# A change to a kernel

A Trainium2 kernel in raw Bass. Each change is traced through the code before it is run; then its result is given, and at the end why.

## The inputs

From the reference program:

~~~python
D_MODEL = 1024
BATCH = 1
SEQ = 512
DEPTH = 1
DEC_BATCH = 1
DEC_SEQ = 1024
PAST_LEN = 128
GRID_W = 64
N_Q_HEADS = 16
N_KV_HEADS = 4
HEAD_DIM = 64
Q_BLOCK = 128
ROPE_THETA = 10000.0
AXIS_DIM = HEAD_DIM // 2
Q_WIDTH = N_Q_HEADS * HEAD_DIM
KV_WIDTH = N_KV_HEADS * HEAD_DIM
SSM_WIDTH = 512
SSM_GROUP = 16
N_SSM_GROUPS = SSM_WIDTH // SSM_GROUP
SSM_STATE = 64
N_DIRECTIONS = 2
STEP_MIN = 1e-3
STEP_MAX = 1e-1
D_FF = 4 * D_MODEL
EPS = 1e-6
IN_WIDTH = Q_WIDTH + 2 * KV_WIDTH + SSM_WIDTH + 2 * D_MODEL
SPLIT_POINTS = (
    Q_WIDTH,
    Q_WIDTH + KV_WIDTH,
    Q_WIDTH + 2 * KV_WIDTH,
    Q_WIDTH + 2 * KV_WIDTH + SSM_WIDTH,
    Q_WIDTH + 2 * KV_WIDTH + SSM_WIDTH + D_MODEL,
)
kernel_name = "hybrid_gated_s5_axial_gqa_encoder"
_drawn_inputs = setup_inputs
def setup_inputs(seed: int = 0) -> dict:
    key = jax.random.key(seed)
    ks = jax.random.split(key, 24)
    f32 = jnp.float32
    def normal(k, shape, scale):
        return jax.random.normal(k, shape, f32) * scale
    n_idx = jnp.arange(SSM_STATE, dtype=f32)
    lam_shape = (DEPTH, N_DIRECTIONS, N_SSM_GROUPS, SSM_STATE)
    return {
        "x_prompt": jax.random.normal(ks[0], (BATCH, SEQ, D_MODEL), f32),
        "x_sample": jax.random.normal(ks[1], (DEC_BATCH, DEC_SEQ, D_MODEL), f32),
        "norm_mix": 1.0 + normal(ks[2], (DEPTH, D_MODEL), 0.02),
        "w_in": normal(ks[3], (DEPTH, D_MODEL, IN_WIDTH), D_MODEL ** -0.5),
        "q_norm": 1.0 + normal(ks[4], (DEPTH, HEAD_DIM), 0.02),
        "k_norm": 1.0 + normal(ks[5], (DEPTH, HEAD_DIM), 0.02),
        "w_attn_proj": normal(ks[6], (DEPTH, Q_WIDTH, D_MODEL), Q_WIDTH ** -0.5),
        "ssm_lambda_re": -0.5 + normal(ks[7], lam_shape, 0.01),
        "ssm_lambda_im": math.pi * n_idx + normal(ks[8], lam_shape, 0.01),
        "ssm_log_step": jax.random.uniform(ks[9], (DEPTH, N_DIRECTIONS, N_SSM_GROUPS), f32,
                                           math.log(STEP_MIN), math.log(STEP_MAX)),
        "ssm_b_re": normal(ks[10], (DEPTH, N_DIRECTIONS, N_SSM_GROUPS, SSM_STATE, SSM_GROUP), SSM_GROUP ** -0.5),
        "ssm_b_im": normal(ks[11], (DEPTH, N_DIRECTIONS, N_SSM_GROUPS, SSM_STATE, SSM_GROUP), SSM_GROUP ** -0.5),
        "ssm_c_re": normal(ks[12], (DEPTH, N_DIRECTIONS, N_SSM_GROUPS, SSM_GROUP, SSM_STATE), SSM_STATE ** -0.5),
        "ssm_c_im": normal(ks[13], (DEPTH, N_DIRECTIONS, N_SSM_GROUPS, SSM_GROUP, SSM_STATE), SSM_STATE ** -0.5),
        "ssm_d": normal(ks[14], (DEPTH, SSM_WIDTH), 1.0),
        "w_glu_a": normal(ks[15], (DEPTH, SSM_WIDTH, D_MODEL), SSM_WIDTH ** -0.5),
        "w_glu_b": normal(ks[16], (DEPTH, SSM_WIDTH, D_MODEL), SSM_WIDTH ** -0.5),
        "w_out": normal(ks[17], (DEPTH, D_MODEL, D_MODEL), D_MODEL ** -0.5),
        "norm_mlp": 1.0 + normal(ks[18], (DEPTH, D_MODEL), 0.02),
        "w_ff1": normal(ks[19], (DEPTH, D_MODEL, D_FF), D_MODEL ** -0.5),
        "w_ff2": normal(ks[20], (DEPTH, D_FF, D_MODEL), D_FF ** -0.5),
    }
def setup_inputs(seed=0):
    import zlib
    import numpy as np
    out = dict(_drawn_inputs(seed))
    spreads = {}
    factors = {'norm_mix': 8.0, 'q_norm': 8.0, 'k_norm': 8.0, 'ssm_lambda_re': 8.0, 'norm_mlp': 3.251}
    for name, (base, spread) in spreads.items():
        noise = np.random.default_rng([zlib.crc32(name.encode()), seed]).standard_normal(out[name].shape)
        drawn = base * np.exp(spread * noise) if base else spread * noise
        out[name] = __import__('jax').numpy.asarray(drawn.astype(out[name].dtype))
    for name, factor in factors.items():
        out[name] = (out[name] * factor).astype(out[name].dtype)
    return out
~~~

## The kernel

This version passes the check below. Parts that the changes do not touch are left out, as marked.

~~~python
import math
from contextlib import ExitStack
import numpy as np
import concourse.bass as bass
from concourse import mybir
ALU = mybir.AluOpType
ACT = mybir.ActivationFunctionType
AX = mybir.AxisListType
F32 = mybir.dt.float32
F32R = mybir.dt.float32r
P = 128
D_MODEL = 1024
D_FF = 4096
HEAD = 64
NQ, NKV = 16, 4
LEN_A, LEN_B = 512, 1024
TOK = LEN_A + LEN_B
BLK = 512
NBLK = TOK // BLK
KD = D_MODEL // P
# ... lines 21 to 26 left out
Q_T, K_T, V_T, U_T, GA_T, GS_T = 0, 8, 10, 12, 16, 24
PROJ_T = 32
def f32(ap):
    return ap.bitcast(F32)
# ... lines 31 to 37 left out
QK_T = V_T
# ... lines 39 to 46 left out
class Stores:
    def __init__(self, nc, ctx):
        sem = lambda name: ctx.enter_context(nc.semaphore(name))
        self.u_v = [sem(f"stored_u_v{s}") for s in range(2)]
        self.gates = [sem(f"stored_gates{c}") for c in range(NBLK)]
        self.y = sem("stored_y")
# ... lines 53 to 59 stand in the diff
        sem = lambda name: ctx.enter_context(nc.semaphore(name))
        half = KD * BLK
        block = self.block = [sb(f"block{c}", [P, 2 * half], F32R) for c in range(NBLK)]
# ... lines 63 to 68 left out
        first, second = f32(self.k1[:, 0, LEN_A:TOK]), f32(block[2])
        self.v_raw = [[t_of[:, t * n:(t + 1) * n] for t in range(2)] for t_of, n in ((first, LEN_A), (second, LEN_B))]
        self.nmax = [st.stage[1][:, 16 * s:16 * s + BLK // P].bitcast(F32R) for s in range(NKV)]
# ... lines 72 to 82 left out
    def load_first_keys(self, sp, roped, n, tok, h0, h1):
        for rows in (0, HEAD):
            sp.dma_start(f32(self.k1[rows:rows + HEAD, h0:h1, tok]),
                         roped[0, NQ + h0:NQ + h1, :, tok].rearrange("h d n -> d h n")
                         ).then_inc(self.k_first_in[n], 16)
    def load_low_keys(self, sp, roped, n, tok, h0, h1):
        sp.dma_start(f32(self.k2[0:HEAD, h0:h1, tok]),
# ... lines 90 to 100 left out
    def load_q(self, sp, roped, kv, head, blk):
        tok = bass.ds(blk * BLK, BLK)
        hi, lo = roped[0][head][:, tok], roped[1][head][:, tok]
        sp.dma_start(f32(self.q1[kv][0:HEAD]), hi).then_inc(self.q_in[kv], 16)
        sp.dma_start(f32(self.q1[kv][HEAD:P]), lo).then_inc(self.q_in[kv], 16)
        sp.dma_start(f32(self.q2[kv][0:HEAD]), hi).then_inc(self.q_in[kv], 16)
    def place_max(self, sp, u, s):
        sp.wait_ge(self.max_found, 4 * u + (2 + BLK // P))
        sp.dma_start(f32(self.q2[s][HEAD:HEAD + 1]).rearrange("o (p j) -> o p j", p=P),
# ... lines 110 to 112 left out
class Ahead:
    N_MIX = 6
    def __init__(self, nc, ctx, mid):
        sb = lambda name, shape, dt=F32: ctx.enter_context(nc.sbuf_tensor(name, shape, dt))
        sem = lambda name: ctx.enter_context(nc.semaphore(name))
        self.v = [sb(f"a_va{i}", [P, LEN_A // P, NKV, P], F32R) for i in range(2)]
        self.y_hi, self.y_lo = (t[:].rearrange("p k h d -> p k (h d)") for t in self.v)
        halves = lambda b: [b[:, i * KD * BLK:(i + 1) * KD * BLK].rearrange("p (k n) -> p k n", k=KD) for i in range(2)]
        self.a_hi, self.a_lo = halves(mid.block[0]), halves(mid.block[1])
        self.h_hi, self.h_lo = halves(mid.block[2])
# ... lines 123 to 128 stand in the diff
        self.mixlo_ready = sem("t_mixlo_ready")
        self.whi_ready = sem("t_whi_ready")
        self.wlo_ready = sem("t_wlo_ready")
# ... lines 132 to 140 left out
    def high(self, act, c, k):
        _, hi, lo = self.chunk(c)
        act.wait_ge(self.first_in, 16 * self.N_MIX)
        half = act.activation(hi[:, k], f32(lo[:, k]), ACT.Copy)
        if k == 1:
            half.then_inc(self.mixhi_ready, 1)
    def low(self, dve, c, k):
        _, hi, lo = self.chunk(c)
        dve.wait_ge(self.mixhi_ready, c + 1)
        half = dve.tensor_tensor(lo[:, k], f32(lo[:, k]), f32(hi[:, k]), ALU.subtract)
        if k == 1:
            half.then_inc(self.mixlo_ready, 1)
def store_outputs(sp, mix_y, y, b_groups, done, chunk_toks=range(CHUNK)):
# ... lines 154 to 158 left out
class Shared:
    def __init__(self, nc, ctx, mid):
        sb = lambda name, shape, dt=F32: ctx.enter_context(nc.sbuf_tensor(name, shape, dt))
        self.x_hi, self.x_lo, self.ident = mid.x_hi, mid.x_lo, mid.ident
        self.rs = sb("x_rs", [P, TOK])
# ... lines 164 to 182 left out
def project(nc, st, sh, x_t, w_in, gain, ones_d, qk_gain, head_mean_d, tables_d, lam_d, step_d, b_d, c_d, d_d,
            sign_d, ident_d, proj, roped):
    with ExitStack() as ctx:
# ... lines 186 to 198 stand in the diff
        slots = [sh.slot[b][:].rearrange("p (k n) -> p k n", k=KD) for b in range(2)]
# ... lines 200 to 206 stand in the diff
        sign = sb("s_sign", [P, 1])
        half_pi = sb("s_half_pi", [P, 1])
        z = sb("s_z", [P, 2, G])
# ... lines 210 to 217 left out
        bb_in = qn[:].rearrange("p s (g c) -> p s g c", g=G)
        tb = [sw[:, i].rearrange("p (g c) -> p g c", g=G) for i in range(2)]
        acc = ctx.enter_context(nc.psum_tensor("p1_acc", [P, 6, BLK], F32))
        mean = ctx.enter_context(nc.psum_tensor("p1_mean", [P, 2, BLK], F32))
        MEAN_BANK = (0, 1, 1)
        gain_in, ones_in = sem("p1_gain_in"), sem("p1_ones_in")
        rope_in = sem("p1_rope_in")
        x_in = [[sem(f"p1_x_in{b}_{j}") for j in range(4)] for b in range(NBLK)]
# ... lines 226 to 236 left out
        wlo_ready = sem("p1_wlo_ready")
        summed = sem("p1_summed")
# ... lines 239 to 244 stand in the diff
        qn_ready = sem("p1_qn_ready")
        sw_ready = sem("p1_sw_ready")
        cos_ready = sem("p1_cos_ready")
        sin_ready = sem("p1_sin_ready")
        sum_ready = sem("p1_sum_ready")
# ... lines 250 to 253 left out
        dve_turn = st.turn
# ... lines 255 to 262 left out
        QK_PAIRS = QK_T // 2
        PAIRS_ = GA_T // 2
        NQK = NBLK * QK_T
        cols = lambda b: slice(b * BLK, (b + 1) * BLK)
        def all_pairs(eng, pair):
            pair(0, False, True)
            pair(1, True, True)
            with eng.Fori(2, QK_PAIRS) as i:
                pair(i, True, True)
            pair(QK_PAIRS, True, False)
            with eng.Fori(QK_PAIRS + 1, PAIRS_) as i:
                pair(i, False, False)
        def is_first(i):
            return isinstance(i, int) and i == 0
        MEAN_LAG, ROPE_LAG, LO_LAG = 2, 3, 4
        def means_due(i, r):
            if is_first(i):
                return (0, 1) if r == 5 else ()
            if isinstance(i, int) and i == 1 and r < 2:
                return (2 * r - 4, 2 * r - 3)
            return (r - MEAN_LAG,)
        ACT_SQ = 5
# ... lines 285 to 291 left out
        with nc.Block() as block:
            @block.sync
            def _(sp):
# ... lines 295 to 311 left out
                load_w(1, 1)
                for j in range(4):
                    load_late(j)
# ... lines 315 to 321 stand in the diff
                wait_read(1, KD)
                sp.dma_start(table, tables_d).then_inc(rope_in, 16)
                sp.wait_ge(wlo_ready, 2)
# ... lines 325 to 327 left out
                def place(i, k):
                    t = k + 6 if k < 0 else k
                    head = 4 * i + (2 * (t // NBLK) - (4 if k < 0 else 0))
                    return bass.ds(head * HEAD, P), cols(t % NBLK)
                rows_of = lambda l: roped[l].rearrange("h d n -> (h d) n")
                def pair(i, behind, own):
                    for r in range(6):
                        if r % NBLK == 0 and not is_first(i):
                            s = r // NBLK
                            sp.wait_ge(wlo_ready, 2 * i + (s + 1))
                            load_w(2 * i + (s + 2), s)
                        k = r - ROPE_LAG
# ... lines 340 to 344 left out
                        if has(i, k, behind, own):
                            sp.wait_ge(lo_ready, 6 * i + (k + 1))
                            rows, tok = place(i, k)
                            sp.dma_start(rows_of(1)[rows, tok], f32(r_lo[:, k % 2])).then_inc(lo_out[k % 2], 16)
                    if behind and not own:
                        sp.dma_start(bb_in, b_d).then_inc(b_in, 16)
                    for s in range(2) if not own else ():
                        sp.wait_ge(evicted, 6 * i + (6 + 3 * s + 3))
                        sp.dma_start(proj[2 * i + s], stage[s][:]).then_inc(stored[s], 16)
                all_pairs(sp, pair)
                for s in range(2):
                    sp.wait_ge(hi_out[s], 16 * (NQK // 2))
                    sp.wait_ge(lo_out[s], 16 * (NQK // 2))
# ... lines 358 to 360 left out
            def _(act):
# ... lines 362 to 365 left out
                def high(s, count):
                    act.wait_ge(w_in_s[s], count)
                    act.activation(w_hi[s][:], w_raw[s][:], ACT.Copy).then_inc(whi_ready, 1)
# ... lines 369 to 372 left out
                def square(b, k):
                    if k == 0:
                        if b == 2:
                            act.wait_ge(x_mean, 1)
                        act.activation(sq_sum[:, b % 2], x_tile(b, k), ACT.Square).then_inc(act_sq, 1)
# ... lines 378 to 380 left out
                    act.activation(squares[k - 1], x_tile(b, k), ACT.Square).then_inc(act_sq, 1)
                high(0, 16)
                for b in range(NBLK):
# ... lines 384 to 393 left out
                for b in range(NBLK):
                    act.wait_ge(x_mean, b + 1)
                    act.activation(rs[:, cols(b)], mean[:, MEAN_BANK[b]], ACT.Ln,
                                   bias=eps[:, 0:1]).then_inc(ln_done, 1)
                    act.wait_ge(ln_done, b + 1)
                    act.activation(rs[:, cols(b)], rs[:, cols(b)],
# ... lines 400 to 405 stand in the diff
                        act.activation(sh.ratio[:], z[:, 0], ACT.Exp, scale=float(CHUNK)).then_inc(polar_ready, 1)
                        act.activation(unit[:, 0, 1], ang[:, 0], ACT.Sin).then_inc(polar_ready, 1)
                        act.activation(unit[:, 0, 0], ang[:, 1], ACT.Sin, scale=-1.0,
                                       bias=half_pi[:, 0:1]).then_inc(polar_ready, 1)
                    for r in range(6):
                        if r in (2, 5):
                            act.wait_ge(summed, 6 * i + (r + 1))
# ... lines 413 to 422 stand in the diff
                            if not first or k >= 2:
                                act.wait_ge(qn_ready, 6 * i + (k - 1))
                            act.activation(head_rs[:, k % 2], mean[:, k % 2], ACT.Ln,
# ... lines 426 to 429 left out
                        k = r - ROPE_LAG
                        if has(i, k, behind, own):
                            act.wait_ge(sum_ready, 6 * i + (k + 1))
                            if not first or k >= 2:
                                act.wait_ge(hi_out[k % 2], 48 * i + 16 * (k // 2))
                            act.activation(r_hi[:, k % 2], qn[:, k % 2], ACT.Copy).then_inc(hi_ready, 1)
                    if first:
# ... lines 437 to 440 left out
            def _(pool):
                steps = 0
                for b in range(NBLK):
# ... lines 444 to 446 left out
                    for k in range(ACT_SQ, KD):
                        pool.wait_ge(x_in[b][k // 2], 16 if b < 2 else 32)
                        first = k == ACT_SQ
                        pool.tensor_tensor(total if first else pool_tmp, x_tile(b, k), x_tile(b, k),
# ... lines 451 to 453 left out
                        if not first:
                            pool.tensor_tensor(total, total, pool_tmp, ALU.add).then_inc(pool_sq, 1)
# ... lines 456 to 466 stand in the diff
                    ins.then_inc(g_done, 1)
                    pool.wait_ge(g_done, n_link[0])
                def tt(out, a, b, op):
                    link(pool.tensor_tensor(out, a, b, op))
                def cmul(out, a, b, t):
# ... lines 472 to 475 left out
                    tt(out[0], t[0], t[1], ALU.subtract)
# ... lines 477 to 499 left out
                for j in range(4):
# ... lines 501 to 505 left out
                    tt(re[:, :, n:2 * n], re[:, :, n:2 * n], c, ALU.subtract)
# ... lines 507 to 509 left out
                tt(T4[0], lb[0], one[0], ALU.subtract)
# ... lines 511 to 537 left out
            def _(dve):
# ... lines 539 to 541 left out
                def low(s, count):
                    dve.wait_ge(whi_ready, count)
                    dve.tensor_tensor(w_lo[s][:], w_raw[s][:], f32(w_hi[s][:]),
                                      ALU.subtract).then_inc(wlo_ready, 1)
                dve.wait_ge(gain_in, 16)
                def split(b, k):
                    dve.wait_ge(xhi_ready, b * KD + k + 1)
                    dve.scalar_tensor_tensor(x_lo[b][:, k], x_tile(b, k), g[:, k:k + 1],
                                             f32(x_hi[b][:, k]), ALU.mult,
                                             ALU.subtract).then_inc(xlo_ready, 1)
                def add_square(b, k):
# ... lines 553 to 555 left out
                    dve.tensor_tensor(sq_sum[:, b % 2], sq_sum[:, b % 2], squares[k - 1],
                                      ALU.add).then_inc(act_added, 1)
                low(0, 1)
                for b in range(NBLK):
# ... lines 560 to 563 left out
                for b in range(NBLK):
                    for k in range(1, ACT_SQ):
                        add_square(b, k)
                dve.wait_ge(rope_in, 48)
                def low_half(i, k):
# ... lines 569 to 572 left out
                    dve.tensor_tensor(r_lo[:, k % 2], qn[:, k % 2], f32(r_hi[:, k % 2]),
                                      ALU.subtract).then_inc(lo_ready, 1)
                def rope(i, k, kind):
                    n, s, tok = 6 * i, k % 2, cols(k % 3)
                    early = is_first(i) and k < 2
                    dve.wait_ge(hrs_ready, n + (k + 1))
                    if not early:
                        dve.wait_ge(lo_ready, n + (k - 1))
                    dve.scalar_tensor_tensor(qn[:, s], stage[k % 6 // 3][:, tok], head_gain[:, kind:kind + 1],
                                             head_rs[:, s], ALU.mult, ALU.mult).then_inc(qn_ready, 1)
                    dve.wait_ge(qn_ready, n + (k + 1))
                    alone(dve, dve_turn)
                    dve.stream_shuffle(sw[:, s], qn[:, s], SWAP).then_inc(sw_ready, 1)
                    dve.wait_ge(sw_ready, n + (k + 1))
                    dve.tensor_tensor(qn[:, s], qn[:, s], table[:, 0, tok], ALU.mult).then_inc(cos_ready, 1)
                def rope_sum(i, k):
                    n, s = 6 * i, k % 2
                    dve.wait_ge(cos_ready, n + (k + 1))
                    dve.wait_ge(sin_ready, n + (k + 1))
                    dve.tensor_tensor(qn[:, s], qn[:, s], sw[:, s], ALU.add).then_inc(sum_ready, 1)
                def pair(i, behind, own, kinds=(0, 0)):
                    first = is_first(i)
                    for r in range(6):
                        s, b = divmod(r, NBLK)
                        dve.wait_ge(summed, 6 * i + (r + 1))
                        if b == 0 and not own and not (isinstance(i, int) and i == QK_PAIRS):
                            dve.wait_ge(stored[s], 16 * i - 16 * QK_PAIRS)
                        if first and r == 0:
                            dve.wait_ge(rs_ready, NBLK)
                        dve.tensor_tensor(stage[s][:, cols(b)], acc[:, r], rs[:, cols(b)],
                                          ALU.mult).then_inc(evicted, 1)
                        if first and r == 2:
                            low(s, 2 * i + (s + 3))
                        k = r - ROPE_LAG
# ... lines 607 to 612 left out
                        if b == 2 and not (first and r == 2):
# ... lines 614 to 638 left out
                with dve.Fori(2, K_T // 2) as i:
                    pair(i, True, True)
                pair(K_T // 2, True, True, (0, 1))
                pair(QK_PAIRS, True, False, (1, 1))
                with dve.Fori(QK_PAIRS + 1, PAIRS_) as i:
                    pair(i, False, False)
            @block.tensor
            def _(pe):
                def x_means(b):
# ... lines 648 to 651 left out
                    pe.wait_ge(act_added, ACT_ADDS * (b + 1))
                    pe.wait_ge(pool_sq, POOL_STEPS * (b + 1))
                    pe.matmul(mean[:, MEAN_BANK[b]], ones[:], sq_sum[:, b % 2], start=True, stop=False)
# ... lines 655 to 666 stand in the diff
                    for r in range(6):
                        s, b = divmod(r, NBLK)
                        if b == 0:
# ... lines 670 to 672 left out
                        for k in range(KD):
                            if first and s == 0:
# ... lines 675 to 678 left out
                        if first and r == 3:
                            x_means(0)
                            x_means(1)
                        if first and r == 4:
                            x_means(2)
# ... lines 684 to 690 stand in the diff
    with ExitStack() as ctx:
        sb = lambda name, shape, dt=F32: ctx.enter_context(nc.sbuf_tensor(name, shape, dt))
        sem = lambda name: ctx.enter_context(nc.semaphore(name))
# ... lines 694 to 711 left out
        u = [groups(st.stage[1][:, i * N:(i + 1) * N]) for i in range(2)]
        rot = [rot_even[:], st.stage[0][:].rearrange("p (x g k) -> p x g k", x=2, g=BATCH)]
# ... lines 714 to 725 left out
        y_out = st.y
# ... lines 727 to 750 left out
        cols = lambda c: slice(c * BLK, (c + 1) * BLK)
# ... lines 752 to 766 left out
        with nc.Block() as block:
            @block.sync
            def _(sp):
# ... lines 770 to 783 left out
                for s in range(2):
                    sp.wait_ge(st.u_v[s], 16 * (GA_T - QK_T) // 2)
                load_u(Batch(None, 0))
                def batch(b, first, last):
                    def store_gate(r):
                        sp.wait_ge(evicted, b.times(GB, r + 3))
                        sp.dma_start(proj[b.times(2, GA_T + r // NBLK)][:, cols(r % NBLK)],
                                     gate[:, r % 2]).then_inc(stored[r % NBLK], 16)
# ... lines 792 to 827 left out
            def _(act):
# ... lines 829 to 837 left out
                def decays(b):
                    act.wait_ge(in_ready, b.times(1, 1))
                    for rows, k0 in ((slice(0, 64), 1), (slice(64, 128), 0)):
                        for k1, n in ((k0, CH_A - 1), (CH_A + k0, CH_B - 1)):
                            act.activation(decay[rows, :, k1:k1 + n],
                                           ratio_b[rows].unsqueeze(2).broadcast_to([64, BATCH, n]),
                                           ACT.Copy).then_inc(decay_ready, 1)
                def batch(b, first, last):
                    def evict(r):
                        act.wait_ge(summed, b.times(GB, r + 1))
                        act.wait_ge(stored[(r - 2) % NBLK], b.times(32, 16 * ((r + 1) // NBLK) + 16))
                        act.activation(gate[:, r % 2], ps[:, G_BANK + r % 2], ACT.Copy).then_inc(evicted, 1)
                    def high(s):
                        act.wait_ge(w_in_s[s], b.times(16, 16))
                        act.activation(w_hi[s][:], w_raw[s][:], ACT.Copy).then_inc(whi_ready, 1)
# ... lines 853 to 855 left out
                    for i in range(2):
                        act.wait_ge(t_done, b.times(2, i + 1))
                        act.activation(in_w[:, i], ps[:, S_BANK + i].rearrange("p (g c) -> p g c", g=BATCH),
                                       ACT.Copy).then_inc(t_read, 1)
# ... lines 860 to 874 left out
            def _(pool):
# ... lines 876 to 902 left out
                def batch(b, first, last):
                    def low(s):
                        pool.wait_ge(whi_ready, b.times(2, s + 3))
                        pool.tensor_tensor(w_lo[s][:], w_raw[s][:], f32(w_hi[s][:]),
                                           ALU.subtract).then_inc(wlo_ready, 1)
# ... lines 908 to 916 left out
                pool.memset(f32(mid.k2[HEAD:HEAD + 1]), 1.0).then_inc(mid.ones_set, 1)
            @block.vector
            def _(dve):
# ... lines 920 to 930 left out
                def parameters(b):
# ... lines 932 to 955 left out
                    dve.scalar_tensor_tensor(out_w[:, 1], wide[0], -1.0, wide[1], ALU.mult,
                                             ALU.subtract).then_inc(out_ready, 1)
# ... lines 958 to 998 left out
                for s in range(2):
                    dve.wait_ge(st.u_v[s], 16 * (GA_T - QK_T) // 2)
# ... lines 1001 to 1092 left out
def attention(nc, st, mid, fore, ps, roped, mix_y, mix, mix_t, w_tail):
    with ExitStack() as ctx:
        sb = lambda name, shape, dt=F32: ctx.enter_context(nc.sbuf_tensor(name, shape, dt))
        sem = lambda name: ctx.enter_context(nc.semaphore(name))
        k1, k2, q1, q2, nmax = mid.k1, mid.k2, mid.q1, mid.q2, mid.nmax
        v1, v2 = ([fore.v[i], sb(f"a_v{i + 1}", [P, LEN_B // P, NKV, P], F32R)] for i in range(2))
        p32 = [sb(f"a_p32{s}", [P, BLK]) for s in range(QKP)]
# ... lines 1100 to 1106 stand in the diff
        v_turned = mid.v_turned
        q_in, nmax_in, max_mm, max_found = mid.q_in, mid.nmax_in, mid.max_mm, mid.max_found
        stored = st.attention
# ... lines 1110 to 1127 left out
        def for_iterations(eng, sq, body):
            body(0, False)
            with eng.Fori(1, sq.iters - 1) as it:
# ... lines 1131 to 1133 left out
        def due(sq, off, it, kv, kt):
            d, at = divmod(off, sq.n)
            if at != kt or (isinstance(it, int) and it == 0 and kv - 1 - d < 0):
# ... lines 1137 to 1147 left out
        def v_part(table, sq, it, kv, kt):
            return table.get((kv, kt)) if sq is A and isinstance(it, int) and it == 0 else None
        def v_place(t, i):
            c, half = divmod(i, 2)
            return t[min(c, 1)][:, max(4 * c - 4, 0):max(4 * c - 4, 0) + 4, 2 * half:2 * half + 2, 0:HEAD]
# ... lines 1153 to 1162 left out
        with nc.Block() as block:
            @block.sync
            def _(sp):
# ... lines 1166 to 1180 left out
                def last_stage(g, kv):
                    if g == 0 and kv == 0:
                        sp.wait_ge(pv_done, QKP + B.s0)
                        sp.wait_ge(v_turned, 6)
                        sp.wait_ge(st.y, 16 * 2 * CHUNK * (GROUPS // BATCH) + 16)
# ... lines 1186 to 1189 left out
                for sq in SEQS:
                    n_blk = sq.iters // 4
                    for bi in range(n_blk):
                        blk = sq.blk0 + bi
                        def iteration(g, first_g, last_g):
                            it = g + 4 * bi
                            last = last_g and bi == n_blk - 1
# ... lines 1197 to 1225 left out
            def _(pool):
                for t, value in ((v1[0], 1.0), (v2[0], 0.0), (v1[1], 1.0)):
                    pool.memset(f32(t[:, :, :, HEAD:P]), value).then_inc(ones_set, 1)
                pool.sem_inc(plo_pool, 3)
                pool.sem_inc(fore.wlo_ready, 2)
                def four_steps(i):
                    for s, phi_done, n in ((0, phi_dve, 1), (2, phi_dve, 2), (3, phi_act, 2)):
                        pool.wait_ge(phi_done, 2 * i + n)
                        pool.wait_ge(pv_done, QKP * i + (s + 1))
                        pool.tensor_tensor(p_lo[s][:], p32[s][:], f32(p_hi[s][:]),
                                           ALU.subtract).then_inc(plo_pool, 1)
# ... lines 1237 to 1239 left out
                pool.wait_ge(fore.whi_ready, 1)
# ... lines 1241 to 1245 left out
                low.then_inc(fore.wlo_ready, 1)
# ... lines 1247 to 1249 left out
            def _(act):
                act.preload_act_table_set(LN_EXP)
                act.sem_inc(exp_done, 2)
                def split_v(i):
                    act.wait_ge(v_turned, i + 1)
                    act.activation(v_place(v1, i), v_from(i), ACT.Copy).then_inc(v1_ready, 1)
                def ln_sums(u, s):
                    act.wait_ge(normed, u + 1)
                    act.activation(den[s][:], ps[HEAD:P, O_BANK + s], ACT.Ln).then_inc(ln_done, 1)
# ... lines 1259 to 1263 left out
                for sq in SEQS:
                    def iteration(it, last):
                        for kv in range(NKV):
                            for kt in range(sq.n):
# ... lines 1268 to 1270 left out
                                act.activation(p32[kt % QKP][:], ps[:, ST_BANK + kt % 2], ACT.Exp,
                                               scale=HEAD ** -0.5).then_inc(exp_done, 1)
                                if kt % 2:
                                    act.wait_ge(exp_done, step + 3)
                                    act.wait_ge(pv_done, step + 1)
                                    act.activation(p_hi[kt % QKP][:], p32[kt % QKP][:],
                                                   ACT.Copy).then_inc(phi_act, 1)
# ... lines 1278 to 1280 left out
                                if sq is B and isinstance(it, int) and it == 0 and (kv, kt) in W_HIGH:
                                    n = W_HIGH[kv, kt]
                                    part = slice(4 * n, 4 * n + 4)
                                    act.wait_ge(fore.w_in_s[0], 16)
                                    high = act.activation(fore.w_hi[0][:, part], fore.w_raw[0][:, part], ACT.Copy)
                                    if n == 1:
                                        high.then_inc(fore.whi_ready, 1)
                                if sq is B and last and (kv, kt) in HIGH:
                                    c, k = divmod(HIGH[kv, kt], 2)
                                    fore.high(act, c, k)
# ... lines 1291 to 1305 left out
            def _(dve):
# ... lines 1307 to 1316 left out
                def low_v(i):
                    dve.wait_ge(v1_ready, i + 1)
                    dve.tensor_tensor(v_place(v2, i), v_from(i), f32(v_place(v1, i)),
                                      ALU.subtract).then_inc(v2_ready, 1)
                for i in range(2):
                    low_v(i)
                dve.memset(f32(v2[1][:, :, :, HEAD:P]), 0.0).then_inc(ones_set, 1)
                def scale_out(u, s):
                    dve.wait_ge(rden_done, u + 1)
                    half = (u - s) * 8
                    dve.wait_ge(stored[s], half)
                    dve.tensor_tensor(o[s][:], ps[0:HEAD, O_BANK + s], den[s][:],
                                      ALU.mult).then_inc(normed, 1)
                for sq in SEQS:
                    def iteration(it, last):
                        for kv in range(NKV):
                            for kt in range(sq.n):
                                step = it * (4 * sq.n) + (sq.s0 + kv * sq.n + kt)
                                if kt % QKP == 2:
                                    dve.wait_ge(phi_act, 2 * four(sq, it, kv, kt) + 1)
                                    dve.wait_ge(pv_done, step)
                                    dve.tensor_tensor(p_lo[1][:], p32[1][:], f32(p_hi[1][:]),
                                                      ALU.subtract).then_inc(plo_dve, 1)
# ... lines 1340 to 1343 left out
                                if sq is B and last and (kv, kt) in LOW:
                                    c, k = divmod(LOW[kv, kt], 2)
                                    fore.low(dve, c, k)
# ... lines 1347 to 1352 left out
                                ahead = next_seq(sq, last, kv)
# ... lines 1354 to 1361 left out
            def _(pe):
# ... lines 1363 to 1374 left out
                def output(sq, unit, s, kt, step, quad):
# ... lines 1376 to 1379 left out
                    first, last = kt == 0, kt == sq.n - 1
                    pe.matmul(out, sq.v1[:, kt, s], p_hi[kt % QKP][:], start=first, stop=False)
                    pe.matmul(out, sq.v2[:, kt, s], p_hi[kt % QKP][:], start=False, stop=False)
                    pe.matmul(out, sq.v1[:, kt, s], p_lo[kt % QKP][:], start=False,
                              stop=last).then_inc(pv_done, 1)
# ... lines 1385 to 1435 left out
def tail(nc, st, fore, mix, proj, x_t, w_tail, gain, ones_d, y_t):
    with ExitStack() as ctx:
        sb = lambda name, shape, dt=F32: ctx.enter_context(nc.sbuf_tensor(name, shape, dt))
        sem = lambda name: ctx.enter_context(nc.semaphore(name))
# ... lines 1440 to 1450 left out
        rs = sb("t_rs", [P, BLK])
# ... lines 1452 to 1498 left out
        gates = proj[GA_T:GS_T + KD].rearrange("(t m) p n -> m p t n", t=2)
        with nc.Block() as block:
            @block.sync
            def _(sp):
# ... lines 1503 to 1508 left out
                for c in range(NBLK):
                    sp.wait_ge(st.gates[c], 16 * (2 * KD) + 16)
                for s in range(2):
                    sp.dma_start(g_raw[s][:], gates[s][:, :, 0:BLK]).then_inc(g_in[s], 16)
                sp.dma_start(gn[:], gain).then_inc(const_in, 16)
                sp.dma_start(ones[:], ones_d).then_inc(const_in, 16)
                def mix_chunk(b, c):
# ... lines 1516 to 1525 left out
                    else:
                        sp.dma_start(g_raw[s][:], gates[s][:, :, blk]).then_inc(g_in[s], 16)
                def one_block(b, more_blocks):
                    blk = bass.ds(b * BLK, BLK)
                    def merge_pair(i, more):
                        for s in range(2):
# ... lines 1532 to 1537 left out
                            if more:
                                sp.wait_ge(sg_ready, b * KD + m + 2)
                                alone(sp, sp_turn)
                                sp.dma_start(g_raw[s][:], gates[m + 2][:, :, blk]).then_inc(g_in[s], 16)
# ... lines 1542 to 1556 left out
                    if more_blocks:
                        for s in range(2):
                            sp.wait_ge(st.attention[s], 16 * (NQ * NBLK // 2))
# ... lines 1560 to 1567 left out
                sp.wait_ge(y_out, NBLK * KD * 16 + 16)
                for s in range(2):
                    sp.wait_ge(w_in_s[s], 16 * (NBLK * TAIL_T // 2 + 1))
            @block.gpsimd
            def _(pool):
                def low(i, s):
                    pool.wait_ge(whi_ready, 2 * i + (s + 1))
                    pool.wait_ge(w_in_s[s], 16 * i + 16)
                    pool.tensor_tensor(w_lo[s][:], w_raw[s][:], f32(w_hi[s][:]),
                                       ALU.subtract).then_inc(wlo_ready, 1)
# ... lines 1578 to 1582 left out
            def _(act):
# ... lines 1584 to 1587 left out
                def w_high(b, j, s):
                    act.wait_ge(w_in_s[s], b * (8 * TAIL_T) + (j - s) * 8 + 16)
                    act.wait_ge(summed, b * TAIL_T + j + 1)
                    act.activation(w_hi[s][:], w_raw[s][:], ACT.Copy).then_inc(whi_ready, 1)
# ... lines 1592 to 1597 left out
                def one_block(b, more_blocks):
                    act.preload_act_table(ACT.Sigmoid)
                    with act.Fori(0, KD // 2) as i:
                        for s in range(2):
# ... lines 1602 to 1612 left out
                            act.activation(a_hi[0][:, m], tc[s][:], ACT.Copy).then_inc(mhi_ready, 1)
                    act.preload_act_table_set(LN_EXP)
                    with act.Fori(0, KD // 2) as i:
                        for s in range(2):
# ... lines 1617 to 1624 left out
                            act.activation(sgb[s][:], x1[:, m], ACT.Square).then_inc(sq_ready, 1)
                    for kind, q, j0 in SECT:
                        def pair(i, first=False):
                            for s in range(2):
# ... lines 1629 to 1636 left out
                                if kind == "f1":
# ... lines 1638 to 1646 left out
                                    act.activation(a_hi[q % 2][:, 2 * i + s], tb[s][:],
                                                   ACT.Square).then_inc(ahi_ready, 1)
# ... lines 1649 to 1652 left out
                        elif more_blocks and (kind, q) in PREFETCH:
                            for i in range(PAIRS):
                                pair(i)
                                c = PREFETCH[kind, q] + i
                                if c < N_MIX:
                                    act.wait_ge(summed, b * TAIL_T + H_FREE + 2)
                                    act.wait_ge(mix_in[c % 2], b * 48 + (c // 2 + 1) * 16)
                                    act.activation(chunk(c)[1], g_raw[c % 2][:], ACT.Copy).then_inc(mixhi_ready, 1)
# ... lines 1661 to 1665 left out
            def _(dve):
# ... lines 1667 to 1672 left out
                def mix_low(b, c, src):
                    _, hi, lo = chunk(c)
                    dve.wait_ge(mixhi_ready, b * N_MIX + c + 1)
                    dve.tensor_tensor(lo, src, f32(hi), ALU.subtract).then_inc(mixlo_ready, 1)
# ... lines 1677 to 1680 left out
                def one_block(b, more_blocks):
                    x_rs = st.stage[0][:, bass.ds(b * BLK, BLK)]
                    with dve.Fori(0, KD // 2) as i:
                        for s in range(2):
# ... lines 1685 to 1702 left out
                            dve.tensor_tensor(a_lo[0][:, 2 * i + s], tc[s][:], f32(a_hi[0][:, 2 * i + s]),
                                              ALU.subtract).then_inc(mlo_ready, 1)
                    dve.memset(rs[:], 0.0).then_inc(sq_step, 1)
                    with dve.Fori(0, KD // 2) as i:
                        for s in range(2):
# ... lines 1708 to 1713 left out
                            dve.scalar_tensor_tensor(h_lo[:, m], x1[:, m], gn[:, bass.ds(m, 1)],
                                                     f32(h_hi[:, m]), ALU.mult,
                                                     ALU.subtract).then_inc(hlo_ready, 1)
                            dve.wait_ge(sq_ready, b * KD + m + 1)
                            dve.wait_ge(sq_step, b * (KD + 1) + m + 3)
                            dve.tensor_tensor(rs[:], rs[:], sgb[s][:], ALU.add).then_inc(sq_step, 1)
                    for kind, q, j0 in SECT:
                        def pair(i):
                            for s in range(2):
                                n = 2 * i + s
                                f = b * (4 * QUART) + 2 * i + (QUART * q + s)
                                if kind == "f1":
# ... lines 1726 to 1729 left out
                                    dve.tensor_tensor(tb[s][:], ta[s][:], rs[:], ALU.mult).then_inc(t_ready, 1)
# ... lines 1731 to 1736 left out
                                    dve.tensor_tensor(a_lo[q % 2][:, n], tc[s][:], f32(a_hi[q % 2][:, n]),
                                                      ALU.subtract).then_inc(alo_ready, 1)
# ... lines 1739 to 1755 left out
            def _(pe):
# ... lines 1757 to 1768 left out
                def mean_square(b):
                    pe.wait_ge(const_in, 32)
                    pe.wait_ge(sq_step, (b + 1) * (KD + 1) + 2)
                    pe.matmul(ps[:, MEAN], ones[:], rs[:], start=True, stop=True).then_inc(mean_done, 1)
# ... lines 1773 to 1816 left out
def encoder_layer(nc, ap, y_t):
# ... lines 1818 to 1821 left out
    with ExitStack() as sems:
        st = Stores(nc, sems)
        mids = sems.enter_context(ExitStack())
        bank_use = sems.enter_context(ExitStack())
# ... lines 1826 to 1833 left out
        fore = Ahead(nc, mids, mid)
# ... lines 1835 to 1902 left out
~~~

## The check

Each version is built for the chip and then run in the instruction-level simulator with its race detector on. The run must end, and the outputs must be finite and agree with the reference within bounds. A version can fail by a data race, a semaphore race, a deadlock, NaN or inf, wrong values, a read of memory that it has not written, or a refusal by the build. The simulator fills memory that was never written with NaN and refuses most reads of bytes that still belong to an earlier tile. The race detector takes semaphore waits and drains, with what follows from them, as order. Queue order serves between TensorE's matmuls and transposes, except in the row-tile case below; on another engine it does not order a compute instruction's write after an earlier compute instruction's read, whatever the distance. It also counts as data races, when nothing orders them, two engines on one PSUM bank and 32-partition quadrant, reads included; two matmuls from different row tiles of one tiling mode into one bank and quadrant; and two Pool instructions in which different Q7 cores both read or both write the same 16 partitions, the cores being counted from each operand's start partition. A wait on an engine's compute instruction covers its earlier compute instructions. Most reads of SBUF or PSUM bytes last written under another tensor's name are refused, padding included.

## Change 1, to the kernel above

~~~diff
--- before.py
+++ after.py
@@ -53,7 +53,6 @@
         self.turn = sem("turn")
         self.attention = [sem(f"stored_attention{s}") for s in range(2)]
         self.stage = [ctx.enter_context(nc.sbuf_tensor(f"stage{s}", [P, TOK], F32)) for s in range(2)]
-        self.o = [ctx.enter_context(nc.sbuf_tensor(f"a_o{s}", [HEAD, BLK], F32)) for s in range(2)]
 class Middle:
     def __init__(self, nc, ctx, st):
         sb = lambda name, shape, dt=F32: ctx.enter_context(nc.sbuf_tensor(name, shape, dt))
@@ -123,6 +122,7 @@
         self.w_raw = [sb(f"t_wraw{s}", [P, KD, P]) for s in range(2)]
         self.w_hi = [sb("t_whi0", [P, KD, P], F32R)]
         self.w_lo = [sb("t_wlo0", [P, KD, P], F32R)]
+        self.o = [sb(f"a_o{s}", [HEAD, BLK]) for s in range(2)]
         self.w_in_s = [sem(f"t_w_in{s}") for s in range(2)]
         self.first_in = sem("t_first_in")
         self.mixhi_ready = sem("t_mixhi_ready")
@@ -186,13 +186,13 @@
         sb = lambda name, shape, dt=F32: ctx.enter_context(nc.sbuf_tensor(name, shape, dt))
         sem = lambda name: ctx.enter_context(nc.semaphore(name))
         x_hi, x_lo, rs, w_raw, w_hi, w_lo, stage = sh.x_hi, sh.x_lo, sh.rs, sh.w_raw, sh.w_hi, sh.w_lo, st.stage
-        sq = sb("p1_sq", [P, 2, BLK])
         g = sb("p1_gain", [P, KD])
         eps = sb("p1_eps", [P, 1])
         ones = sb("p1_ones", [P, P])
         table = sh.slot[1][:, 0:2 * TOK].rearrange("p (x n) -> p x n", x=2)
         head_gain = sb("p1_head_gain", [P, 2])
-        hmean = sb("p1_hmean", [P, P])
+        hmean_in, hmean = sb("p1_hmean_in", [P, P]), sb("p1_hmean", [P, P], F32R)
+        sq_hi, sq_lo = (sb(f"p1_{n}", [P, 2, BLK], F32R) for n in ("sq_hi", "sq_lo"))
         head_rs, qn, sw = (sb(f"p1_{n}", [P, 2, BLK]) for n in ("head_rs", "qn", "sw"))
         r_hi, r_lo = (sb(f"p1_{n}", [P, 2, BLK], F32R) for n in ("r_hi", "r_lo"))
         sq_sum, pool_sum, pool_tmp = head_rs, sw, qn[:, 0]
@@ -200,7 +200,7 @@
         late = [stage[i % 2][:, i // 2 * BLK:(i // 2 + 1) * BLK] for i in (0, 2, 1, 3, 4, 5)]
         late += [f32(r_hi[:, i]) for i in range(2)]
         x_tile = lambda b, k: slots[b][:, k] if b < 2 else late[k]
-        squares = [sq[:, 0], sq[:, 1], f32(r_lo[:, 0]), f32(r_lo[:, 1])]
+        squares = [rs[:, 2 * BLK:], qn[:, 1], f32(r_lo[:, 0]), f32(r_lo[:, 1])]
         G = GROUPS
         lam = sb("s_lam", [P, 2, G])
         lstep = sb("s_lstep", [P, G])
@@ -239,6 +239,9 @@
         evicted = sem("p1_evicted")
         stored = st.u_v
         hsq_ready = sem("p1_hsq_ready")
+        hmean_set = sem("p1_hmean_set")
+        hsq_hi_ready = sem("p1_hsq_hi_ready")
+        hsq_lo_ready = sem("p1_hsq_lo_ready")
         hmean_ready = sem("p1_hmean_ready")
         hln_done = sem("p1_hln_done")
         hrs_ready = sem("p1_hrs_ready")
@@ -315,7 +318,7 @@
                 sp.dma_start(ones[:], ones_d).then_inc(ones_in, 16)
                 for dst, src in ((lam, lam_d), (lstep, step_d), (sign, sign_d), (sh.dd, d_d), (sh.ident, ident_d)):
                     sp.dma_start(dst[:], src).then_inc(par_in, 16)
-                sp.dma_start(hmean[:], head_mean_d).then_inc(rope_in, 16)
+                sp.dma_start(hmean_in[:], head_mean_d).then_inc(rope_in, 16)
                 sp.dma_start(head_gain[:], qk_gain).then_inc(rope_in, 16)
                 sp.wait_ge(wlo_ready, 1)
                 load_w(2, 0)
@@ -400,6 +403,9 @@
                                    ACT.Exp, scale=-0.5).then_inc(rs_ready, 1)
                 def pair(i, behind, own):
                     first = is_first(i)
+                    if first:
+                        act.wait_ge(rope_in, 48)
+                        act.activation(hmean[:], hmean_in[:], ACT.Copy).then_inc(hmean_set, 1)
                     if behind and not own:
                         act.wait_ge(angle_ready, 1)
                         act.activation(mag[:], z[:, 0], ACT.Exp).then_inc(polar_ready, 1)
@@ -413,10 +419,14 @@
                             high(r // NBLK, 16 * i + 32)
                         if has(i, r, behind, own):
                             act.wait_ge(evicted, 6 * i + (6 + r + 1))
+                            if not first or r >= 4:
+                                act.wait_ge(sum_ready, 6 * i + (r - 3))
+                            act.activation(sw[:, r % 2], stage[r // 3][:, cols(r % 3)],
+                                           ACT.Square).then_inc(hsq_ready, 1)
+                            act.wait_ge(hsq_ready, 6 * i + (r + 1))
                             if not first or r >= 2:
                                 act.wait_ge(hmean_ready, 6 * i + (r - 1))
-                            act.activation(sq[:, r % 2], stage[r // 3][:, cols(r % 3)],
-                                           ACT.Square).then_inc(hsq_ready, 1)
+                            act.activation(sq_hi[:, r % 2], sw[:, r % 2], ACT.Copy).then_inc(hsq_hi_ready, 1)
                         k = r - MEAN_LAG
                         if has(i, k, behind, own):
                             act.wait_ge(hmean_ready, 6 * i + (k + 1))
@@ -456,11 +466,24 @@
                             steps += 1
                             pool.wait_ge(pool_sq, steps)
                 pool.wait_ge(rope_in, 48)
-                with pool.Fori(0, QK_PAIRS) as i:
+                def square_low(i, r):
+                    pool.wait_ge(hsq_hi_ready, 6 * i + (r + 1))
+                    pool.tensor_tensor(sq_lo[:, r % 2], sw[:, r % 2], f32(sq_hi[:, r % 2]),
+                                       ALU.subtract).then_inc(hsq_lo_ready, 1)
+                def sine(i, r):
+                    pool.wait_ge(sw_ready, 6 * i + (r + 1))
+                    pool.tensor_tensor(sw[:, r % 2], sw[:, r % 2], table[:, 1, cols(r % 3)],
+                                       ALU.mult).then_inc(sin_ready, 1)
+                for r in range(6):
+                    square_low(0, r)
+                    if r >= ROPE_LAG:
+                        sine(0, r - ROPE_LAG)
+                with pool.Fori(1, QK_PAIRS) as i:
                     for r in range(6):
-                        pool.wait_ge(sw_ready, 6 * i + (r + 1))
-                        pool.tensor_tensor(sw[:, r % 2], sw[:, r % 2], table[:, 1, cols(r % 3)],
-                                           ALU.mult).then_inc(sin_ready, 1)
+                        square_low(i, r)
+                        sine(i, r - ROPE_LAG)
+                for r in range(6 - ROPE_LAG, 6):
+                    sine(QK_PAIRS - 1, r)
                 n_link = [0]
                 def link(ins):
                     n_link[0] += 1
@@ -655,12 +678,13 @@
                     pe.matmul(mean[:, MEAN_BANK[b]], ones[:], pool_sum[:, b % 2], start=False,
                               stop=True).then_inc(x_mean, 1)
                 def head_mean(i, k):
-                    pe.wait_ge(hsq_ready, 6 * i + (k + 1))
+                    pe.wait_ge(hsq_lo_ready, 6 * i + (k + 1))
                     if is_first(i):
                         pe.wait_ge(rs_ready, NBLK)
                     else:
                         pe.wait_ge(hln_done, 6 * i + k)
-                    pe.matmul(mean[:, k % 2], hmean[:], sq[:, k % 2], start=True,
+                    pe.matmul(mean[:, k % 2], hmean[:], sq_hi[:, k % 2], start=True, stop=False)
+                    pe.matmul(mean[:, k % 2], hmean[:], sq_lo[:, k % 2], start=False,
                               stop=True).then_inc(hmean_ready, 1)
                 def pair(i, behind, own):
                     first = is_first(i)
@@ -684,7 +708,7 @@
                         for k in means_due(i, r):
                             if has(i, k, behind, own):
                                 if first:
-                                    pe.wait_ge(rope_in, 48)
+                                    pe.wait_ge(hmean_set, 1)
                                 head_mean(i, k)
                 all_pairs(pe, pair)
 def gates_and_states(nc, st, sh, mid, ps, w_in, proj, mix, roped):
@@ -1100,7 +1124,7 @@
         p_hi = [sb(f"a_phi{s}", [P, BLK], F32R) for s in range(QKP)]
         p_lo = [sb(f"a_plo{s}", [P, BLK], F32R) for s in range(QKP)]
         den = [sb(f"a_den{s}", [HEAD, BLK]) for s in range(2)]
-        o = st.o
+        o = fore.o
         ST_BANK, O_BANK, MX_BANK = 0, 2, 4
         V_BANK = (O_BANK, O_BANK + 1, MX_BANK, MX_BANK + 1, MX_BANK, MX_BANK + 1)
         k_first_in, k_in, ones_set = mid.k_first_in, mid.k_in, mid.ones_set
~~~

### Trace

1. Hunks in order.
- `Stores.o` is removed, and `Ahead.o` is added as `[HEAD, BLK]` x2. `attention` now uses `o = fore.o`.
- In `project`, `sq` (4 KiB per partition) goes. `hmean_in`, an F32R `hmean`, and `sq_hi`/`sq_lo` (4 KiB each) come in.
- `squares[0]` becomes `rs[:, 2 * BLK:]` and `squares[1]` becomes `qn[:, 1]`.
- Three semaphores are added: `hmean_set`, `hsq_hi_ready`, `hsq_lo_ready`.
- SP loads `hmean_in`, and ACT copies it to `hmean`.
- ACT writes the head squares into `sw[:, r % 2]`, then copies them to `sq_hi`.
- Pool gets `square_low` (`sw - sq_hi`), with `sine` delayed by 3 tiles.
- PE's `head_mean` becomes two matmuls, and its waits move to `hsq_lo_ready` and `hmean_set`.

2. `o`. Its first writer is `scale_out`, under the new name, and the `stored[s]` wait is unchanged. `tail` still waits on `st.attention`. `fore` is also used by `tail`, so the tile outlives `attention`. In `project` the sum is +4096 (`sq_lo`) +512 (`hmean_in`), with 4 KiB of `o` gone from `Stores`. The growth is small.

3. `squares`. Is `rs[:, 1024:1536]` still in use as a square when ACT writes `rs` there? ACT writes `cols(2)` at b=2 after `x_mean` reaches 3. PE gives that only after `act_added` reaches `ACT_ADDS * 3`, by which point every square has been read by DVE. Closed. `qn[:, 1]` is next written by DVE in `rope(0, 1)`, after `hrs_ready`, which lies behind `rs_ready`. Pool's temporary is `qn[:, 0]`, the other half. Closed.

4. `hmean`. ACT waits `rope_in` 48, which is all three loads (`hmean_in`, `head_gain`, `table`). It then writes F32R by an ACT Copy, and PE waits `hmean_set` 1. Both operands of each new matmul are F32R. The start flag is on the first matmul and the stop on the second, into bank `k % 2` of `mean`. The writes precede the reads. Closed.

5. `sq_hi` and `sq_lo` slot reuse. `sq_hi[r % 2]` is rewritten after `hmean_ready` reaches 6i + r - 1, which is tile r-2 done in PE. `sq_lo` of tile r follows `hsq_hi_ready` r+1, so it sits behind that same wait. Closed.

6. The steady order of one `sw` slot. Tile T's square at ACT step T waits `sum_ready` T-3, which means the rope sum of tile T-4 is done. In the same slot, tile T-2's shuffle comes later, at DVE step T+1. So the order is sum(T-4), square(T), `sq_hi`(T), `square_low`(T), shuffle(T-2), sine(T-2), sum(T-2), square(T+2). Middle trip, i=2, r=0 (T=12): the wait is `sum_ready` 9, tile 8 summed, whose sine(8) came on Pool after `square_low`(11). Does square(12) also follow `square_low`(10)? Yes, since that precedes sine(7) in Pool's order and sine(7) precedes sum(7). Closed for r >= 4 and later pairs.

7. Now the first pair, where `if not first or r >= 4` drops that wait for r = 0..3. Slots: r=0 writes `sw[:, 0]`, r=1 `sw[:, 1]`, r=2 `sw[:, 0]` again, r=3 `sw[:, 1]` again. At r=0 and r=1 the old contents are `pool_sum`. PE reads those before `x_mean` 3, which ACT has waited for. Closed for those two.

8. r=2: what orders ACT's square(2) into `sw[:, 0]` after the reads of square(0)? There are two readers.
 - ACT's own `sq_hi`(0). At r=1 ACT waits `hsq_ready` 2 on square(1), issued after `sq_hi`(0). A wait on an instruction covers earlier ones, so this reader is ordered.
 - Pool's `square_low(0, 0)`, which reads `sw[:, 0]` after `hsq_hi_ready` 1 and increments `hsq_lo_ready`. ACT never waits on `hsq_lo_ready`.

9. Indirect paths for the Pool reader. Before square(2), ACT passes `wait_ge(summed, 3)`, the weight wait inside `high(0, 32)`, and `wait_ge(evicted, 9)`.
 - `summed` 3 comes from PE's projection of tile 2, while `head_mean(0, 0)`, the first waiter on `hsq_lo_ready`, comes after tile 5 (`return (0, 1) if r == 5`).
 - `evicted` 9 is DVE's third eviction (6 is the offset the other waits carry). It precedes every `rope` and `rope_sum`, so no `sin_ready` wait lies before it.
 - The weight load behind `high` is released by `wlo_ready`, which is DVE's.
 - `hmean_ready` 1 would imply `square_low(0)`, but the `hmean_ready` wait at r=2 is printed after the Square into `sw`, and guards only `sq_hi`.
 So nothing orders ACT's write of `sw[:, 0]` with Pool's read of the same bytes.

10. r=3 repeats it in slot 1. ACT has passed `hmean_ready` 1, which implies `square_low(0)` only, since `head_mean(0, 0)` waits `hsq_lo_ready` 1. `square_low(1)` reads `sw[:, 1]` while square(3) writes it, with no wait between. The later `hmean_ready` 2 again comes after the write.

11. A third place: DVE's shuffle(0) writes `sw[:, 0]`, while Pool's `square_low(0, 2)` reads it. `rope(0, 0)` waits `hrs_ready` 1, and `early` skips `lo_ready`. `hrs_ready` 1 covers ACT's `sq_hi`(2), but not Pool's read that follows it. From tile 1 on, the sum of the preceding tile, if DVE issues it before the next `rope`, carries Pool's progress. That call and the body of `alone` are left out, so this place adds only weight.

12. Deadlock? Pool's `square_low(0, 2)` needs `sq_hi`(2), which needs `hmean_ready` 1, from PE after tile 5. PE's `head_mean(0, 0)` needs `hsq_lo_ready` 1, already given. Tile 4's square needs `sum_ready` 1, behind `sine(0, 0)`, which Pool issues after `square_low(0, 3)`. That needs `hmean_ready` 2 and `hsq_lo_ready` 2. The chain moves on. At the end, Pool's last three sines, tiles 3, 4 and 5 of the last pair, follow the loop. No cycle appears.

13. Pool legality: `sw`, `sq_hi` and `sq_lo` are SBUF, and every operand starts at partition 0, so each core keeps to its own partitions. In the Pool loop `(r - ROPE_LAG) % 2` for r=0 is 1, and tile 6i-3 is odd, so the slot is right.

14. Weighing. The unordered ACT write over Pool's read at the first pair, r=2, holds whatever the timing, since no semaphore path leads from `square_low(0)` to square(2). The r=3 case is the same. In practice Pool may finish early, so values could come out right, but the race detector counts order from waits. The forecast is a data race on `sw`, in the first pair.

Verdict before the run: it fails with a data race (chance of passing: 6 in 100).

### Result

The version failed with a data race.

~~~text
RaceCondition: Single-core race (core 0)
WRITE(p1_sw) without proper synchronization with prior op READ(p1_sw) which is Pool instruction #21, but this WRITE is only synchronized with Pool instructions through #20.
Prior Instruction I-818 :  PL TensorTensor wait:S[p1_hsq_hi_ready]>=1 out=[dt.float32r@p1_sq_lo_set:[[1024, 128], [1, 512]]] in=[dt.float32@p1_sw_set:[[1024, 128], [1, 512]], dt.float32@p1_sq_hi_set:[[1024, 128], [1, 512]]] op=AluOpType.subtract  update:S[p1_hsq_lo_ready]++1
Current Instruction I-439 : ACT Activation wait:S[p1_evicted]>=9 out=[dt.float32@p1_sw_set:[[1024, 128], [1, 512]]] in=[dt.float32@stage0_set+1024:[[1536, 128], [1, 512]], 0, 1, 0] func=ActivationFunctionType.Square  update:S[p1_hsq_ready]++1
~~~

## Trying a fix

Steps 8 and 9 found it. `I-439`, the Square behind `p1_evicted` 9, is r=2; `I-818`, Pool #21 behind `p1_hsq_hi_ready` 1, is `square_low(0, 0)`. ACT is ordered only through Pool #20. Steps 10 and 11 name the same slip at r=3 and in the first shuffle; all need `hsq_lo_ready`.

~~~diff
--- before.py
+++ after.py
@@ -422,4 +422,6 @@
                             if not first or r >= 4:
                                 act.wait_ge(sum_ready, 6 * i + (r - 3))
+                            elif r >= 2:
+                                act.wait_ge(hsq_lo_ready, r - 1)
                             act.activation(sw[:, r % 2], stage[r // 3][:, cols(r % 3)],
                                            ACT.Square).then_inc(hsq_ready, 1)
@@ -602,4 +604,6 @@
                     if not early:
                         dve.wait_ge(lo_ready, n + (k - 1))
+                    else:
+                        dve.wait_ge(hsq_lo_ready, k + 3)
                     dve.scalar_tensor_tensor(qn[:, s], stage[k % 6 // 3][:, tok], head_gain[:, kind:kind + 1],
                                              head_rs[:, s], ALU.mult, ALU.mult).then_inc(qn_ready, 1)
~~~

Squares 2 and 3 now follow `square_low` 0 and 1. Shuffles 0 and 1 follow `square_low` 2 and 3, counts 3 and 4. Those Pool reads need only `hmean_ready` 1 and 2, which PE gives without any rope, so no cycle appears. No space is added. The remaining risk is the left-out DVE order: from tile 2 on, the preceding tile's sum likely comes before the shuffle and carries Pool's progress. A numeric miss could also show now. Chance of passing: 87 in 100.

The patched version failed with a data race.

~~~text
RaceCondition: Single-core race (core 0)
WRITE(a_v2) without proper synchronization with prior op READ(s_gate) that updates stored_gates2 to 272, but this WRITE only waited on stored_gates2 >= 256. The prior op is SDMA packets on HWDGE queue of SP (qSPDynamicHW) engines 0,1,2,3,4,5,6,7,8,9,10,11,12,13,14,15 (#491 on engine 0).
Prior Instruction I-3461 :  SP DMACopy wait:S[g_evicted]>=50 out=[dt.float32@proj_scratch_set+6095872:[[1536, 128], [1, 512]]] in=[dt.float32@s_gate_set+512:[[1024, 128], [1, 512]]] queue=qSPDynamicHW mode=Copy oob_is_err=True cce_op=AluOpType.bypass single_packet=False ant_dge_precooked=True  update:S[stored_gates2]+=16
Current Instruction I-7374 : DVE Memset out=[dt.float32@a_v2_set+64:[[4096, 128], [128, 32], [1, 64]]] mode=Const constant=0  update:S[a_ones_set]++1
~~~

### A second try, on top of the first

The first fault is gone: no `p1_sw` race remains, and another one that it hid now shows. The DVE memset `I-7374` of `v2[1]` (`a_v2`) writes bytes that the last store of `s_gate`, `I-3461`, still reads. That store waits `g_evicted` 50, batch 7, r=5, and takes `stored_gates2` to 272; the memset is ordered only behind 256. Moving `o` out of `Stores` set it off: likely the tensors of `gates_and_states` sit 4 KiB lower, while those of `attention` stay, as `fore.o` takes the space back. So the gate buffer now lies under `a_v2`. With the tensors where they now lie, a repair must order the memset after the stores' reads. The final count of each gate semaphore is `16 * (2 * KD) + 16`, 272, as `tail` waits. Store r=4 reads the other half and ends on `stored_gates1`, so all three counts are awaited; `o` stays where the change put it.

~~~diff
--- before.py
+++ after.py
@@ -1349,4 +1349,6 @@
                 for i in range(2):
                     low_v(i)
+                for c in range(NBLK):
+                    dve.wait_ge(st.gates[c], 16 * (2 * KD) + 16)
                 dve.memset(f32(v2[1][:, :, :, HEAD:P]), 0.0).then_inc(ones_set, 1)
                 def scale_out(u, s):
~~~

At 272 on each semaphore every gate store has landed, so the memset and the later DVE writes into `a_v2` follow their reads. The stores need nothing from `attention`, so the waits bring no cycle, and no space is added. The risk is the same shift elsewhere: another tensor of `gates_and_states` may now lie under one that ACT or Pool writes early, as Pool's memset of `v1[1]` does, with its order in left-out lines. Chance of passing: 72 in 100.

The patched version passed the check.

The last run passes. It confirms that the patched version has neither reported race and does not deadlock; it was not run on a chip. The patch cures both faults by real waits. The overlap of the memset and later DVE work with the last gate stores is given up. The 4 KiB shift is a guess at left-out lines. No run tested alone the waits at r=3, before the shuffles or on `st.gates[1]`; `st.gates[0]` adds nothing, since the r=5 evict already waited `stored[0]`. Only the waits for squares 2 and 3 could be had by moving the `hmean_ready` wait before the Square; that move would not order shuffle(0) after `square_low(0, 2)`. So "all need `hsq_lo_ready`" in the first try is too strong for the squares.

## Why change 1 failed

The deciding rule, that a write needs synchronisation after another engine's read, comes from the message. In the kernel before the change only PE read the head squares, in `sq`, and `hmean_ready` was waited before the Square.

The second fault falls under the same rule, for a DMA's read: an engine's write to bytes that a store still reads must be ordered, directly or through another wait, after that store's reads, as a wait for its full completion count does, and a lower count alone does not cover that store. The printed lines before the memset hold no wait for that last count; what kept these bytes apart before the change is not printed, likely the placement of the tensors.

The Trainium skill's architecture page says engines run independently and unsynchronised access to the same memory is a real hazard, so a chip is exposed too; whether Pool would be late there is not run.

The trace in hindsight. Steps 8 and 9 decided the first fault, and they hold. Step 10's race at r = 3 is real by the printed waits: `hmean_ready` 1 covers only `square_low(0)`. Step 11's race, shuffle(0) over the read by `square_low(0, 2)`, is closed in the patched version by `hsq_lo_ready` 3. No message reports either, so neither was seen to fail. Step 6 lists `square_low(T), shuffle(T-2)` as an order without a closing line; for tiles from 2 on it depends on where `rope_sum` is called, which is left out, as step 11 admits. The pass agrees with that order but does not print it. It also bears out step 12's finding of no cycle, with the patched waits added.

Step 2 weighed the move of `o` by its own waits and by the space total. It did not ask which tensors of one phase come to lie under those of another once a tile leaves `Stores`, and so missed the fault that the second message shows on `a_v2`. Step 14's forecast named the first race rightly.

To carry over. When a buffer is reused as scratch and gains a reader on another engine, check for every trip, first-trip exceptions included, that a wait implying that reader stands before the next write of the slot, not merely before a later instruction of the same round. When a tile moves between owners, check also which tensors now share bytes across phases, and that the last uses of the old one, its stores' reads included, are ordered before the new writes.
